# Encoder layer with attention, gated long convolution and squared-ReLU MLP

A Trainium2 kernel in Tile, and a series of changes to it. Each change is traced through the code, then its result is given.

The kernel projects normalised tokens, runs attention beside an FFT-style long convolution, mixes both through an output projection and applies an MLP, with most large matmuls computed by `mm3` from high and low F32R parts. In `mix`, a loop over 16 token tiles keeps three in flight: `products` for the current tile, `squared`, `normed` and `turned` for `old`, and `taken` for `older`. `taken` moves the transposed tiles into `k.sa` (two slots) and `k.sb` (one slot), and queues closures in `sums` that form the Winograd operand sums and send them to `k.ml` or `k.mo_d`. `add_up` and `split` drain the lists `sums` and `splits` a few items per iteration, so the place of each call sets the code order of those instructions. Tracked dependencies between tile accesses supply the semaphores, and `in_order` keeps code order on the PE, DVE, Activation and Pool engines.

## The inputs

The reference program's inputs, by name, type and shape:

~~~text
x: float32 [1, 2048, 1024]
norm1_g: float32 [1, 1024]
w_in: float32 [1, 1024, 2304]
q_norm_g: float32 [1, 64]
k_norm_g: float32 [1, 64]
hy_conv_w: float32 [1, 3, 1536]
hy_conv_b: float32 [1, 1536]
filt_w1: float32 [1, 33, 64]
filt_b1: float32 [1, 64]
filt_w2: float32 [1, 64, 64]
filt_b2: float32 [1, 64]
filt_w3: float32 [1, 64, 64]
filt_b3: float32 [1, 64]
filt_w4: float32 [1, 64, 2048]
filt_freq: float32 [1, 64]
filt_deltas: float32 [1, 2048]
hy_skip_d: float32 [1, 2, 512]
attn_out_g: float32 [1, 512]
hy_out_g: float32 [1, 512]
w_out: float32 [1, 1024, 1024]
norm2_g: float32 [1, 1024]
w_mlp_in: float32 [1, 1024, 4096]
w_mlp_out: float32 [1, 4096, 1024]
final_g: float32 [1024]
~~~

## The kernel

This version passes the check below. Parts that the changes do not touch are left out, as marked.

~~~python
import math
from contextlib import ExitStack
from itertools import chain, islice
import numpy as np
import concourse.bass as bass
import concourse.tile as tile
from concourse import mybir
from concourse.masks import make_identity
F32 = mybir.dt.float32
F32R = mybir.dt.float32r
I32 = mybir.dt.int32
AF = mybir.ActivationFunctionType
ALU = mybir.AluOpType
AX = mybir.AxisListType
PSUM = bass.MemoryType.PSUM
DRAM = bass.MemoryType.DRAM
P = 128
SEQ = 2048
DM = 1024
NT = SEQ // P
ND = DM // P
HD = 64
NQ = 8
NKV = 2
G = NQ // NKV
QW = NQ * HD
HYW = 512
DFF = 4096
NF = DFF // 256
EPS = 1e-6
RSQRT_BITS = float(0x5F3759DF)
def f32(ap):
    return ap.bitcast(F32)
class Ctx:
    pass
def setup(tc, ctx, a):
# ... lines 37 to 39 left out
    k.cpool = ctx.enter_context(tc.tile_pool(name="cpool", bufs=1))
    k.dram = ctx.enter_context(tc.tile_pool(name="dram", bufs=1, space=DRAM))
    k.ident = k.cpool.tile([P, P], F32, name="ident")
    make_identity(nc, k.ident)
    k.identr = k.cpool.tile([P, P], F32R, name="identr")
    nc.vector.tensor_copy(out=k.identr[:], in_=k.ident[:])
    k.norm = k.cpool.tile([P, 4], F32, name="norm")
    aligned(k.cpool, 64)
    k.q_d = k.dram.tile([NQ, P, SEQ], F32, name="q_d")
    k.k_d = k.dram.tile([NKV, 2, P, SEQ], F32, name="k_d")
    k.v_d = k.dram.tile([NT, P, NKV, HD], F32, name="v_d")
    k.aT_d = k.dram.tile([2, DM, SEQ], F32, name="aT_d")
    k.att_d = k.dram.tile([SEQ, QW], F32, name="att_d")
    k.h_d = k.dram.tile([SEQ, DM], F32, name="h_d")
    k.taps_d = k.dram.tile([2, HYW, 2 * SEQ], F32, name="taps_d")
    k.F_d = k.dram.tile([2, 17, P, 2, HYW], F32, name="F_d")
    k.z_d = k.dram.tile([HYW, SEQ], F32, name="z_d")
    k.zp_d = k.dram.tile([2, HYW, SEQ], F32, name="zp_d")
    k.n2_d = k.dram.tile([HYW], F32, name="n2_d")
    k.uw_d = k.dram.tile([3 * HYW // P, P, 2, ND, P], F32, name="uw_d")
    k.h2_d = k.dram.tile([SEQ, DM], F32, name="h2_d")
    k.mo_d = k.dram.tile([7, P, 4, 512], F32, name="mo_d")
    k.H_d = k.dram.tile([7, NF, 2, P, 512], F32, name="H_d")
    k.u_d = k.dram.tile([3 * HYW, SEQ], F32, name="u_d")
    return k
def aligned(pool, n):
    pool.tile([P, n // 4], F32, name="gap", bufs=1)
def sbuf(k, name, bufs=1, **kw):
    return k.tc.tile_pool(name=name, bufs=bufs, reuse_waits="tile", **kw)
class Banks:
    def __init__(self, k, name, single, double=()):
        self.bufs = {**dict(single), **dict(double)}
        self.double = dict(double)
        assert sum(self.bufs.values()) + sum(self.double.values()) <= 8
        self.cm = k.tc.tile_pool(name=name, bufs=1, space=PSUM, reuse_waits="tile")
    def __enter__(self):
        self.pool = self.cm.__enter__()
        return self
    def __exit__(self, *e):
        return self.cm.__exit__(*e)
    def get(self, tag, name, dtype=F32):
        shape = [P, 2, 512] if tag in self.double else [P, 512]
        return self.pool.tile(shape, dtype, name=name, tag=tag, bufs=self.bufs[tag])
def rstd_steps(k, pool, ssq, n, width, name, got):
    nc = k.nc
    y = pool.tile([P, width], F32, name=name + "y")
    r = pool.tile([P, width], F32, name=name, bufs=2)
    e = pool.tile([P, width], F32, name=name + "e")
# ... lines 88 to 94 left out
    nc.vector.scalar_tensor_tensor(out=r[:], in0=e[:], scalar=1.5, in1=r[:], op0=ALU.add, op1=ALU.mult)
    got.append(r)
def rstd_from_root(*args):
    got = []
    pump(rstd_steps(*args, got), 3)
    return got[0]
def spaced(gen, n):
    for i, _ in enumerate(gen):
        yield
        if i % n == n - 1:
            yield
# ... lines 106 to 113 left out
def in_order(tc):
    e = mybir.EngineType
    return tc.manual_schedule(engines={e.PE, e.DVE, e.Activation, e.Pool})
def pump(gen, n=1):
    for _ in range(n):
        if gen is None or next(gen, "done") == "done":
            return
def mm3(k, out, l_hi, l_lo, r_hi, r_lo, start, stop):
    mm = k.nc.tensor.matmul
    mm(out, l_hi, r_hi, start=start, stop=False)
    mm(out, l_hi, r_lo, start=False, stop=False)
    mm(out, l_lo, r_hi, start=False, stop=stop)
XL, FL = 1, 3
def qkv_proj(k, pa, ps, side):
    nc, a = k.nc, k.a
    x, w_in = a["x"][0], a["w_in"][0]
    root = pa.tile([P, 1], F32, name="root", bufs=1)
    nc.vector.memset(root[:], 1.0)
    nc.scalar.activation(out=root[:], in_=root[:], func=AF.Sqrt)
    k.g1 = k.cpool.tile([P, ND], F32, name="g1")
    nc.scalar.dma_start(out=k.g1[:], in_=a["norm1_g"][0].rearrange("(d p) -> p d", p=P),
                        allow_slow_non_contiguous=True)
    unit = pa.tile([P, HD], F32, name="unit", bufs=1)
    nc.gpsimd.memset(unit[:], 0.0)
    nc.gpsimd.memset(unit[:, 0:1], 1.0)
    W = QW + 2 * NKV * HD
    wh = pa.tile([P, ND, W], F32R, name="wh", bufs=1)
    wl = pa.tile([P, ND, W], F32R, name="wl", bufs=1)
    def load_w(c0, c1):
        for d in range(ND):
            raw = pa.tile([P, c1 - c0], F32, name=f"wraw{c0}", bufs=2)
            nc.sync.dma_start(out=raw[:], in_=w_in[d * P:(d + 1) * P, c0:c1])
            nc.scalar.mul(out=wh[:, d, c0:c1], in_=raw[:], mul=k.g1[:, d:d + 1])
            nc.vector.scalar_tensor_tensor(out=wl[:, d, c0:c1], in0=raw[:], scalar=k.g1[:, d:d + 1],
                                           in1=f32(wh[:, d, c0:c1]), op0=ALU.mult, op1=ALU.subtract)
    def load_x(t):
        xt = pa.tile([P, DM], F32, name="xt", bufs=2)
        nc.sync.dma_start(out=xt[:], in_=x[t * P:(t + 1) * P, :])
        return xt
    def normed(t, xt):
        xs = pa.tile([P, DM], F32, name="xs", bufs=XL + 1)
        ssq = pa.tile([P, 1], F32, name="ssq")
        nc.scalar.activation(out=xs[:], in_=xt[:], func=AF.Square, accum_out=ssq[:])
        r = rstd_from_root(k, pa, ssq[:], DM, 1, "rstd")
        nc.scalar.mul(out=xs[:], in_=xt[:], mul=r[:])
        return xs
    def turned(t, xs):
        hi = pa.tile([P, ND, P], F32R, name="ah", bufs=2)
        lo = pa.tile([P, ND, P], F32R, name="al", bufs=2)
        for d0 in range(0, ND, 4):
            tp = ps.get("tp", "tp")
            for d in range(4):
                nc.tensor.transpose(tp[:, d * P:(d + 1) * P], xs[:, (d0 + d) * P:(d0 + d + 1) * P], k.ident[:])
            c = tp[:].rearrange("p (d t) -> p d t", t=P)
            nc.scalar.copy(out=hi[:, d0:d0 + 4], in_=c)
            nc.vector.tensor_sub(out=lo[:, d0:d0 + 4], in0=c, in1=f32(hi[:, d0:d0 + 4]))
        for i, part in enumerate((hi, lo)):
            nc.sync.dma_start(out=k.aT_d[i, :, t * P:(t + 1) * P].rearrange("(d p) t -> p d t", p=P), in_=f32(part[:]))
        return hi, lo
    def project(hi, lo, c0, cw):
        o = ps.get("qk", "qkv")
        for d in range(ND):
            mm3(k, o[:, :cw], hi[:, d], lo[:, d], wh[:, d, c0:c0 + cw], wl[:, d, c0:c0 + cw], d == 0, d == ND - 1)
        return o
    NH = NQ + NKV
    def taken(t, oq, okv):
        y = pa.tile([P, NH, HD], F32, name="y", bufs=2)
        nc.scalar.copy(out=y[:, :NQ], in_=oq[:].rearrange("p (h e) -> p h e", e=HD))
        nc.scalar.copy(out=y[:, NQ:], in_=okv[:, :P].rearrange("p (h e) -> p h e", e=HD))
        v = pa.tile([P, NKV, HD], F32, name="v")
        nc.scalar.copy(out=v[:], in_=okv[:, P:2 * P].rearrange("p (h e) -> p h e", e=HD))
        nc.sync.dma_start(out=k.v_d[t], in_=v[:])
        z = pa.tile([P, NH, HD], F32, name="z", bufs=2)
        nc.scalar.activation(out=z[:, :NQ], in_=oq[:].rearrange("p (h e) -> p h e", e=HD), func=AF.Square)
        nc.scalar.activation(out=z[:, NQ:], in_=okv[:, :P].rearrange("p (h e) -> p h e", e=HD), func=AF.Square)
        cs = pa.tile([P, 2, HD], F32, name="cs", bufs=2)
        nc.sync.dma_start(out=cs[:], in_=a["rope"][t * P:(t + 1) * P])
        for i, s in enumerate((slice(0, NQ), slice(NQ, NH))):
            n = s.stop - s.start
            nc.gpsimd.tensor_mul(out=y[:, s], in0=y[:, s], in1=qkg[:, i:i + 1].to_broadcast([P, n, HD]))
        w = pa.tile([P, NH, HD], F32, name="w", bufs=2)
        nc.gpsimd.tensor_mul(out=w[:], in0=y[:], in1=cs[:, 0:1].to_broadcast([P, NH, HD]))
        return y, z, w, cs
    def norm_rope(t, y, z, w, cs):
        ss = pa.tile([P, NH], F32, name="ss")
# ... lines 199 to 201 left out
        zv = z[:].rearrange("p h (a b e) -> p h a b e", a=2, b=2)
        sv = cs[:, 1].rearrange("p (a b e) -> p a b e", a=2, b=2)
        for ax in range(2):
            for b in range(2):
# ... lines 206 to 209 left out
        hl = pa.tile([P, NH, 2, HD], F32R, name="hl", bufs=FL)
# ... lines 211 to 213 left out
    def twice(hl):
        kk = pa.tile([P, NKV, 2, 2, HD], F32R, name="kk", bufs=FL - 1)
        nc.gpsimd.tensor_copy(out=kk[:, :, :, 0], in_=f32(hl[:, NQ:]))
        nc.gpsimd.tensor_copy(out=kk[:, :, 0, 1], in_=f32(hl[:, NQ:, 0]))
        nc.gpsimd.tensor_copy(out=kk[:, :, 1, 1], in_=unit[:].unsqueeze(1).to_broadcast([P, NKV, HD]))
        return hl, kk
    def finish(t, hl, kk, g):
# ... lines 221 to 224 left out
        qs = pa.tile([P, 4, P], F32R, name="qs", bufs=3)
        nc.scalar.copy(out=qs[:], in_=f32(tp[:]).rearrange("p (h t) -> p h t", t=P))
        ts = slice(t * P, (t + 1) * P)
        if g < 2:
            dst = k.q_d[4 * g:4 * g + 4, :, ts].rearrange("h p t -> p h t")
# ... lines 230 to 237 left out
    qkg = pa.tile([P, 2, HD], F32, name="qkg", bufs=1)
# ... lines 239 to 271 left out
def u_proj(k, pu, ps):
# ... lines 273 to 275 left out
    H, NB = 512, 4
    cw = pu.tile([P, 3, nct], F32, name="cw", bufs=1)
    nc.sync.dma_start(out=cw[:], in_=a["hy_conv_w"][0].rearrange("w (c p) -> p w c", p=P),
                      allow_slow_non_contiguous=True)
    cb = pu.tile([P, nct], F32, name="cb", bufs=1)
    nc.sync.dma_start(out=cb[:], in_=a["hy_conv_b"][0].rearrange("(c p) -> p c", p=P),
                      allow_slow_non_contiguous=True)
    edge = pu.tile([P, nct, 2], F32, name="edge", bufs=1)
    aligned(pu, 64)
    def load_a(b, d):
        t = pu.tile([P, 2, H], F32R, name="aT", bufs=ND)
        nc.sync.dma_start(out=f32(t[:]), in_=k.aT_d[:, d * P:(d + 1) * P, b * H:(b + 1) * H].rearrange("a p t -> p a t"))
        return t
    def load_w(b, ct):
        w = pu.tile([P, 2, ND, P], F32R, name="uw", bufs=2)
# ... lines 291 to 294 left out
        raw = pu.tile([P, ND, P], F32, name="uraw", bufs=2)
        nc.sync.dma_start(out=raw[:], in_=w_in[:, c0:c0 + P].rearrange("(d p) c -> p d c", p=P))
        def split():
            for d in range(ND):
                nc.scalar.mul(out=w[:, 0, d], in_=raw[:, d], mul=k.g1[:, d:d + 1])
                if d in UW_VEC:
                    nc.vector.scalar_tensor_tensor(out=w[:, 1, d], in0=raw[:, d], scalar=k.g1[:, d:d + 1],
                                                   in1=f32(w[:, 0, d]), op0=ALU.mult, op1=ALU.subtract)
                else:
                    nc.gpsimd.tensor_mul(out=raw[:, d], in0=raw[:, d], in1=k.g1[:, d:d + 1].to_broadcast([P, P]))
                    nc.gpsimd.tensor_sub(out=w[:, 1, d], in0=raw[:, d], in1=f32(w[:, 0, d]))
                yield
            nc.sync.dma_start(out=k.uw_d[ct], in_=f32(w[:]))
            yield
# ... lines 309 to 313 left out
    for b in range(NB):
        last = b == NB - 1
        for ct in range(nct):
# ... lines 317 to 320 left out
            u = pu.tile([P, H + 3], F32, name="u", bufs=2)
# ... lines 322 to 342 left out
            y = pu.tile([P, H + 1], F32, name="uy", bufs=2)
# ... lines 344 to 350 left out
def load_k(k, pool, kv, b, bufs):
    c = []
    for part in range(2):
        t = pool.tile([P, 512], F32R, name="kt", bufs=bufs)
        k.nc.sync.dma_start(out=f32(t[:]), in_=k.k_d[kv, part, :, b * 512:(b + 1) * 512])
        c.append(t)
    return c
def load_q(k, n):
    kv, t = n // NT, n % NT
    q = k.early.tile([P, G, P], F32R, name="q", bufs=3)
    q2 = k.early.tile([P, G, P], F32R, name="q2", bufs=3)
# ... lines 362 to 365 left out
def load_v(k, pool, half):
    v = pool.tile([P, NT // 2, NKV, HD], F32, name="vt", bufs=1)
    t0 = half * NT // 2
    k.nc.sync.dma_start(out=v[:], in_=k.v_d[t0:t0 + NT // 2].rearrange("t p h e -> p t h e"))
    return v
def attention(k, a1, ps, side):
    nc = k.nc
    fold = a1.tile([P, 96], F32, name="fold", bufs=1)[:, :HD + 1]
# ... lines 374 to 376 left out
    one = a1.tile([P, P], F32, name="one", bufs=1)
    nc.vector.memset(one[:], 1.0)
    ones = a1.tile([P, P], F32R, name="ones", bufs=1)
    nc.vector.tensor_copy(out=ones[:], in_=one[:])
    def peak(u, i):
# ... lines 382 to 384 left out
        if i == 0:
            u.top = a1.tile([P, G, 4], F32, name="top", bufs=2)
        nc.vector.tensor_reduce(out=u.top[:, h, b:b + 1], in_=s[:], axis=AX.X, op=ALU.max, negate=True)
        if i == 15:
            low = a1.tile([P, 16], F32, name="low", bufs=2)[:, :G]
            nc.vector.tensor_reduce(out=low, in_=u.top[:], axis=AX.X, op=ALU.min)
            u.diag = a1.tile([P, G, P], F32R, name="diag", bufs=2)
            nc.vector.tensor_mul(out=u.diag[:], in0=k.ident[:].unsqueeze(1).to_broadcast([P, G, P]),
                                 in1=low.unsqueeze(2).to_broadcast([P, G, P]))
    def shift(u):
        s = ps.get("sc", "sh")
        nc.tensor.matmul(s[:], ones[:], u.diag[:].rearrange("p h t -> p (h t)"), start=True, stop=True)
        nc.scalar.copy(out=u.q2[HD:], in_=s[HD:].rearrange("p (h t) -> p h t", t=P))
    def weights(u, j):
        s = ps.get("st", "st")
        b, c = j // 4, slice(j % 4 * P, (j % 4 + 1) * P)
        hi, lo = kt[u.kv, b]
        nc.tensor.matmul(s[:], lo[:, c], u.q2[:].rearrange("p h t -> p (h t)"), start=True, stop=False)
        nc.tensor.matmul(s[:], hi[:, c], u.q[:].rearrange("p h t -> p (h t)"), start=False, stop=True)
        p = a1.tile([P, 512], F32, name="p", bufs=PB)
        nc.scalar.activation(out=p[:], in_=s[:], func=AF.Exp)
        if j == 0:
            u.p0 = p
            u.sum = a1.tile([P, 512], F32, name="sum", bufs=2)
        elif j < 15:
            nc.gpsimd.tensor_add(out=u.sum[:], in0=u.p0[:] if j == 1 else u.sum[:], in1=p[:])
        else:
            u.os = [a1.tile([P, 512], F32, name="os", bufs=OSB) for i in range(2)]
            for i in range(2):
                rows = slice(i * HD, (i + 1) * HD)
                nc.gpsimd.tensor_add(out=u.os[i][HD:], in0=u.sum[rows], in1=p[rows])
        return u, j, p
    def weighted(u, j, p):
        if j == 0:
            u.o = ps.get("o", "o")
        cols = slice(j % 2 * HD, (j % 2 + 1) * HD)
        nc.tensor.matmul(u.o[cols], vt[j // 8][:, j % 8, u.kv], p[:], start=j < 2, stop=j > 13)
        if j == 15:
            for i in range(2):
                nc.scalar.copy(out=u.os[i][:HD], in_=u.o[i * HD:(i + 1) * HD])
            u.both = a1.tile([P, 512], F32, name="ob", bufs=1)
            nc.gpsimd.tensor_add(out=u.both[:], in0=u.os[0][:], in1=u.os[1][:])
    def finish(u):
# ... lines 428 to 431 left out
        r = a1.tile([P, 16], F32, name="r", bufs=2)[:, :G]
        nc.vector.reciprocal(out=r, in_=fv[:, :, HD])
        ao = a1.tile([P, G, HD], F32, name="ao", bufs=2)
# ... lines 435 to 437 left out
    def begin(n):
# ... lines 439 to 443 left out
        if n == 0:
            vt.append(load_v(k, a1, 1))
        if 0 < n < NT and n % 3 == 0 and n // 3 <= 3:
            kt[1, n // 3 - 1] = load_k(k, a1, 1, n // 3 - 1, 10)
# ... lines 448 to 456 left out
    for step in range(-AHEAD, total + FIN + 1):
        if 0 <= step < total:
            hold.append(weights(units[step // 16], step % 16))
        if step == 16 * NT - 12:
            kt[1, 3] = load_k(k, k.early, 1, 3, 4)
        i = step + AHEAD
        if i < total:
            if i % 16 == 0:
                units.append(begin(i // 16))
            peak(units[i // 16], i % 16)
        if i >= SH + 16 and (i - SH) % 16 == 0 and i - SH <= total:
# ... lines 468 to 483 left out
LAG, RUN = 2, 8
AHEAD = 22
SH = 2
PB = 14
RATE = 1.0
MA, MB = 1, 6
START = 0
FIN = 3
OSB = 2
UW_VEC = 0, 1, 2, 3, 4, 5, 6, 7
NOP = 8
NRAW = 4
def mix_weights(k, pool, part):
    nc, a = k.nc, k.a
    wo, raws = [], []
    for c in range(4):
        r0 = (4 * part + c) * P
        raw = pool.tile([P, DM], F32, name="oraw", tag="raw", bufs=NRAW)
        (nc.scalar if part else nc.sync).dma_start(out=raw[:], in_=a["w_out"][0, r0:r0 + P, :])
        raws.append(raw)
    yield
    for c, raw in enumerate(raws):
        g = k.go[:, 4 * part + c:4 * part + c + 1]
        hi, lo = (k.wa.tile([P, DM], F32R, name="wo", tag="op", bufs=NOP) for _ in range(2))
        nc.scalar.mul(out=hi[:], in_=raw[:], mul=g)
        nc.vector.scalar_tensor_tensor(out=lo[:], in0=raw[:], scalar=g, in1=f32(hi[:]),
                                       op0=ALU.mult, op1=ALU.subtract)
        wo.append((hi, lo))
        yield wo
def mix_setup(k, pool):
    nc, a = k.nc, k.a
    k.go = k.wa.tile([P, 8], F32, name="go")
# ... lines 516 to 520 left out
    k.hssq = k.wa.tile([P, NT], F32, name="hssq")
# ... lines 522 to 524 left out
def operand_parts(k, src):
    hi = k.wa.tile([P, 4, P], F32R, name="oh", bufs=2)
    lo = k.wa.tile([P, 4, P], F32R, name="ol", bufs=2)
    k.nc.scalar.copy(out=hi[:], in_=src)
    k.nc.vector.tensor_sub(out=lo[:], in0=src, in1=f32(hi[:]))
    return hi, lo
def att_operands(k, ps, t, got):
    nc = k.nc
    ax = k.wa.tile([P, QW], F32, name="mx", bufs=2)
# ... lines 534 to 536 left out
    sq = k.wa.tile([P, 4, P], F32, name="sq")
    ssq = k.wa.tile([P, 16], F32, name="assq", bufs=2)[:, :1]
# ... lines 539 to 542 left out
    yield
    got.extend(operand_parts(k, tp[:].rearrange("p (c t) -> p c t", t=P)))
    yield from rstd_steps(k, k.wa, ssq, QW, 1, "ar", got)
def hy_load(k, n, t):
    first = n < 2
    parts = []
    for i in range(2):
        name = "mx" if n % 3 == 2 else ("oh", "ol")[i]
        p = k.wa.tile([P, 4, P], F32R, name=name, bufs=2)
        src = k.zp_d[i, :, t * P:(t + 1) * P].rearrange("(c p) t -> p c t", p=P)
        for c in range(4 if first else 1):
            cs = slice(c, c + 1) if first else slice(0, 4)
            k.nc.sync.dma_start(out=f32(p[:, cs]), in_=src[:, cs])
        parts.append(p)
    return parts
def project(k, ps, j, h, wo, hi, lo, r):
    d = ps.get("s", "op")
    js = slice(j * 512, (j + 1) * 512)
    for c in range(4):
        mm3(k, d[:], hi[:, c], lo[:, c], wo[c][0][:, js], wo[c][1][:, js], c == 0, c == 3)
        yield
    k.nc.vector.scalar_tensor_tensor(out=h, in0=d[:], scalar=r[:], in1=h, op0=ALU.mult, op1=ALU.add)
def att_part(k, pool, ps, ts):
# ... lines 566 to 568 left out
    for i, t in enumerate(ts):
        nxt = []
        steps = att_operands(k, ps, ts[i + 1], nxt) if i + 1 < len(ts) else iter(())
        for j in range(2):
            at = slice(t * P, (t + 1) * P), slice(j * 512, (j + 1) * 512)
            h = pool.tile([P, 512], F32, name="h", bufs=HB)
            nc.sync.dma_start(out=h[:], in_=x[at])
# ... lines 576 to 580 left out
CYCLE = (5, 1), (1, 0), (2, 0), (3, 1), (6, 0), (4, 1), (7, 0)
USES = 1, 2, 6, 7, 5, 3, 4
def products(n):
    return [(i - back, p) for i in range(n + 1) for p, back in CYCLE if 0 <= i - back < n]
def left_sums(engine, s1, s2, s3, s4, a11, a12, a21, a22):
    engine.tensor_add(out=s1, in0=a21, in1=a22)
    engine.tensor_sub(out=s2, in0=s1, in1=a11)
    engine.tensor_sub(out=s3, in0=a11, in1=a21)
    engine.tensor_sub(out=s4, in0=a12, in1=s2)
def right_sums(engine, t1, t2, t3, b11, b12, b22):
    engine.tensor_sub(out=t1, in0=b12, in1=b11)
    engine.tensor_sub(out=t2, in0=b22, in1=t1)
    engine.tensor_sub(out=t3, in0=b22, in1=b12)
M_SLOT = {1: 0, 2: 1, 3: 3, 4: 6, 5: 4, 6: 5, 7: 2}
def mix(k, mo, pool, ps, wo, mlp):
    nc, a = k.nc, k.a
    g2 = pool.tile([P, ND], F32, name="g2", bufs=1)
    nc.scalar.dma_start(out=g2[:], in_=a["norm2_g"][0].rearrange("(d p) -> p d", p=P), allow_slow_non_contiguous=True)
    k.mh, k.ml = ([mo.tile([P, 4, 512], F32R, name=f"m{part}{i}", bufs=1) for i in range(7)] for part in "hl")
# ... lines 600 to 602 left out
    def load(n):
        u = Ctx()
        u.n, u.t, u.order = n, tiles[n], order[n]
        u.h = pool.tile([P, DM], F32, name="h", bufs=3)
# ... lines 607 to 609 left out
        return u
    def products(u, j, cs):
        if u.d is None:
            u.d = [ps.get("s", "op") for _ in range(2)]
        js = slice(j * 512, (j + 1) * 512)
        for c in cs:
            mm3(k, u.d[j][:], u.parts[0][:, c], u.parts[1][:, c], wo[c][0][:, js], wo[c][1][:, js], c == 0, c == 3)
    def added(u, j):
        js = slice(j * 512, (j + 1) * 512)
        nc.vector.scalar_tensor_tensor(out=u.h[:, js], in0=u.d[j][:], scalar=hr[:, u.t:u.t + 1], in1=u.h[:, js],
                                       op0=ALU.mult, op1=ALU.add)
    def squared(u):
        nc.scalar.activation(out=u.m[:], in_=u.h[:], func=AF.Square, scale=DM ** -0.5, accum_out=u.ssq[:])
    def room(u):
        u.m = mo.tile([P, DM], F32, name="m", tag="raw", bufs=NRAW)
        u.ssq = pool.tile([P, 1], F32, name="r2s", bufs=2)
    def normed(u):
        nc.sync.dma_start(out=k.h2_d[u.t * P:(u.t + 1) * P, :], in_=u.h[:])
        y, r, e = (pool.tile([P, 1], F32, name=f"r2{x}", bufs=2) for x in "yre")
        nc.vector.tensor_scalar(out=y[:], in0=u.ssq[:], scalar1=EPS, scalar2=None, op0=ALU.add)
        nc.scalar.activation(out=e[:], in_=y[:], func=AF.Sqrt)
        nc.vector.reciprocal(out=r[:], in_=e[:])
        nc.vector.tensor_mul(out=e[:], in0=r[:], in1=r[:])
        nc.vector.scalar_tensor_tensor(out=e[:], in0=e[:], scalar=-0.5, in1=y[:], op0=ALU.mult, op1=ALU.mult)
        nc.vector.scalar_tensor_tensor(out=r[:], in0=e[:], scalar=1.5, in1=r[:], op0=ALU.add, op1=ALU.mult)
        nc.vector.tensor_scalar_mul(out=u.m[:, :512], in0=u.h[:, :512], scalar1=r[:])
        nc.scalar.mul(out=u.m[:, 512:], in_=u.h[:, 512:], mul=r[:])
    def turned(u):
        u.tp = ps.get("x", "mt")
        for c in range(2):
            for d in range(4):
                nc.tensor.transpose(u.tp[:, c, d * P:(d + 1) * P], u.m[:, (4 * c + d) * P:(4 * c + d + 1) * P],
                                    k.ident[:])
    def taken(u):
        half, i, s = u.order
        cs = slice(i * P, (i + 1) * P)
        if s == 0:
            k.sa = pool.tile([P, 2, 4, P], F32, name="sa", bufs=2)
        else:
            k.sb = pool.tile([P, 5, 4, P], F32, name="sb", bufs=1)
        b = k.sb if s else k.sa
        for c in range(2):
            for d in range(4):
                nc.scalar.mul(out=b[:, c, d], in_=u.tp[:, c, d * P:(d + 1) * P], mul=g2[:, 4 * c + d:4 * c + d + 1])
        if s:
            op = [k.sa[:, 0], k.sa[:, 1]] + [k.sb[:, j] for j in range(5)]
            b11, b21, b12, b22, t1, t2, t4 = op
            engine = nc.gpsimd if half and i == 3 else nc.vector
            def keep(*js):
                for j in js:
                    dst = k.mo_d[j, :, :, cs] if half else f32(k.ml[j][:, :, cs])
                    nc.sync.dma_start(out=dst, in_=op[j])
            def sub(out, in0, in1, *js):
                engine.tensor_sub(out=out, in0=in0, in1=in1)
                keep(*js)
            keep(0, 1)
            sums.append(lambda: sub(t1, b12, b11, 4))
            sums.append(lambda: sub(t2, b22, t1, 5, 3))
            sums.append(lambda: sub(b12, b22, b12, 2))
            sums.append(lambda: sub(t4, b21, t2, 6))
            if not half:
                sums.append(lambda: splits.extend((j, cs) for j in (0, 1, 5, 3, 4, 2, 6)))
    def add_up(n):
        for _ in range(min(n, len(sums))):
            sums.pop(0)()
    def split(n):
        for _ in range(min(n, len(splits))):
            j, cs = splits.pop(0)
            hi, lo = k.mh[j][:, :, cs], k.ml[j][:, :, cs]
            nc.scalar.copy(out=hi, in_=f32(lo))
            nc.vector.tensor_sub(out=lo, in0=f32(lo), in1=f32(hi))
    sums, splits = [], []
    queue = [load(0), load(1)]
    old = older = None
    for n in range(NT):
        u = queue.pop(0)
        if n + 2 < NT:
            queue.append(load(n + 2))
        if n == NT - 2:
            next(mlp)
# ... lines 690 to 698 left out
                products(u, j, (3,))
        elif n < NT - 1:
            for j in range(2):
                products(u, j, range(4))
        else:
            for c in range(4):
                for j in range(2):
                    products(u, j, (c,))
        if old:
            added(old, 1)
            squared(old)
            add_up(3)
            normed(old)
            if older:
                taken(older)
            turned(old)
        room(u)
        if n < NT - 1:
            added(u, 0)
            split(3)
        older, old = old, u
    add_up(99)
    split(99)
    next(mlp)
    for j in range(2):
        added(old, j)
    squared(old)
    add_up(99)
    normed(old)
    taken(older)
    turned(old)
    taken(old)
    add_up(99)
LEAD = 5
def mlp_in(k, mo, ps):
    nc, a = k.nc, k.a
    NB = 2 * DFF // 256
    raws, sums, ops, blk = {}, {}, {}, {}
    k.mi = None
    def load(n):
        raws[n] = []
        for i in range(2):
            raw = mo.tile([P, ND, P], F32, name="w1raw", tag="raw", bufs=NRAW)
            f0 = n % (NB // 2) * 256 + i * P
            nc.sync.dma_start(out=raw[:], in_=a["w_mlp_in"][0, :, f0:f0 + P].rearrange("(d p) f -> p d f", p=P))
            raws[n].append(raw)
    def prepare(n, p):
        if p == 6 and n == 0:
            load(1)
        if p == 1:
            q = {f"{r + 1}{c + 1}": raws[n][r][:, 4 * c:4 * c + 4] for r in range(2) for c in range(2)}
            sums[n] = {1: q["11"], 2: q["12"], 4: q["22"], 0: q}
        if p == 6:
            t = [k.mi.tile([P, 4, P], F32, name=f"ws{i}", bufs=1 + (i == 3))[:] for i in range(4)]
            q = sums[n][0]
            left_sums(nc.gpsimd if n else nc.vector, *t, q["11"], q["12"], q["21"], q["22"])
            sums[n].update({3: t[3], 5: t[0], 6: t[1], 7: t[2]})
        op = k.wa.tile([P, 2, 4, P], F32R, name="wop", tag="op", bufs=NOP)
        nc.scalar.copy(out=op[:, 0], in_=sums[n][p])
        nc.vector.tensor_sub(out=op[:, 1], in0=sums[n][p], in1=f32(op[:, 0]))
        ops[n, p] = op
        if p == 4 and n + 2 < NB:
            load(n + 2)
    def right(p):
        j = M_SLOT[p]
        nc.sync.dma_start(out=f32(k.ml[j][:]), in_=k.mo_d[j])
        nc.scalar.copy(out=k.mh[j][:], in_=f32(k.ml[j][:]))
        nc.vector.tensor_sub(out=k.ml[j][:], in0=f32(k.ml[j][:]), in1=f32(k.mh[j][:]))
    def tile(name, bufs):
        return k.mi.tile([P, 512], F32, name=name, bufs=bufs)
    def extra(name, tag, bufs):
        return k.wa.tile([P, 512], F32, name=name, tag=tag, bufs=bufs)
    def add(x, u, name="r", bufs=4, t=None):
        t = t or tile(name, bufs)
        nc.vector.tensor_add(out=t[:], in0=x, in1=u[:])
        return t
    def keep(n, p, t):
        half, f = n // (NB // 2), n % (NB // 2)
        nc.sync.dma_start(out=k.H_d[p - 1, f, half], in_=t[:])
    def square(t, vector):
        if vector:
            nc.vector.scalar_tensor_tensor(out=t[:], in0=t[:], scalar=0.0, in1=t[:], op0=ALU.max, op1=ALU.mult)
        else:
            nc.scalar.activation(out=t[:], in_=t[:], func=AF.Relu)
            nc.gpsimd.tensor_mul(out=t[:], in0=t[:], in1=t[:])
    def bank(p):
        return ps.get("x", "g")[:, 0] if p in (7, 3) else ps.get("s", "g")[:]
    def product(n, p):
        op, j, g = ops.pop((n, p)), M_SLOT[p], bank(p)
        for c in range(4):
            mm3(k, g, op[:, 0, c], op[:, 1, c], k.mh[j][:, c], k.ml[j][:, c], c == 0, c == 3)
        return g
# ... lines 791 to 794 left out
    for x in seq[:2]:
        prepare(*x)
        early.append(product(*x))
    yield
    for x in seq[2:LEAD]:
# ... lines 800 to 842 left out
OUT_ORDER = 1, 6, 7, 4, 2, 5, 3
def mlp_out(k, pool, ps):
# ... lines 845 to 848 left out
    for t in range(8):
        hs[0, t] = pool.tile([P, DM], F32, name="hs0", bufs=8)
    k.gf = pool.tile([P, DM], F32, name="gf", bufs=1)
    held = {"o": [pool.tile([P, DM], F32, name="o", bufs=4)], "wr": [], "ah": [], "x": [], "bh": [], "ar": []}
    def get(name, shape, bufs, dtype=F32):
        if held[name]:
            return held[name].pop()
        return pool.tile(shape, dtype, name=name, bufs=bufs)
    def raw_w():
        return get("wr", [P, 512], WRB)
    def kept():
        return get("x", [P, 512], 2 * NF)
    def parts_h():
        return get("ah", [P, 2, DM], 3, F32R)
    def parts_w():
        return get("bh", [P, 2, 512], 3, F32R)
    def raw_h():
        return get("ar", [P, DM], 3)
    for name, new in ("wr", raw_w), ("ah", parts_h):
        held[name] = [new()]
    for t in range(8):
        hs[1, t] = pool.tile([P, DM], F32, name="hs1", bufs=8)
# ... lines 871 to 873 left out
    def load_w(t, r, c, f, queue=nc.sync):
        queue.dma_start(out=t[:], in_=w_out[r, f, :, c * 512:(c + 1) * 512])
        return t
# ... lines 877 to 896 left out
    def split_w(out, src):
        nc.scalar.copy(out=out[0], in_=src)
        nc.vector.tensor_sub(out=out[1], in0=src, in1=f32(out[0]))
    def prepare(i):
# ... lines 901 to 923 left out
        if not i:
            for g in range(2):
                s = slice(g * 512, (g + 1) * 512)
                nc.scalar.copy(out=h[:, 0, s], in_=raw[:, s])
                nc.vector.tensor_sub(out=h[:, 1, s], in0=raw[:, s], in1=f32(h[:, 0, s]))
        if p == 5:
            x, = last[f]
            last[f] = [pool.tile([P, 512], F32R, name="x", bufs=2 * NF)[:] for part in range(2)]
            split_w(last[f], x[:])
    def load_hs(s, t):
        r0 = t // 4 * DM + s * 512 + t % 4 * P
        nc.sync.dma_start(out=hs[s, t][:], in_=k.h2_d[r0:r0 + P, :])
    def done(p, t, y):
        def add(engine, s, c, x):
            h = hs[s, t][:, c * 512:(c + 1) * 512]
            engine.tensor_add(out=h, in0=x[:], in1=h)
# ... lines 940 to 953 left out
    def final(s, t):
        h = hs[s, t]
        o = get("o", [P, DM], 4)
        ssq = pool.tile([P, 1], F32, name="fs", bufs=2)
# ... lines 958 to 990 left out
OLOAD, OPREP = 3, 2
WRB = 4
MAGIC = 1.5 * 2.0 ** 23
TWO_PI = (6.28125, 0.0019353071795864769)
PI_IN = 3.1415925
def sin_argument(k, pool, ps, bias, freq):
    nc = k.nc
    x = pool.tile([P, 512], F32, name="sx", bufs=6)
    n = pool.tile([P, 512], F32, name="sn", bufs=2)
# ... lines 1000 to 1007 left out
FH = 64
def filter_hidden(k, f1, ps):
    nc, a = k.nc, k.a
    H = FH
    w1 = f1.tile([66, P], F32, name="w1")
    w2 = f1.tile([P, P], F32, name="w2")
    w3 = f1.tile([P, 2, P], F32, name="w3")
    fb = f1.tile([P, 3], F32, name="fb")
    fr = f1.tile([P, 1], F32, name="fr")
    for t in (w1, w2, w3):
        nc.gpsimd.memset(t[:], 0.0)
    for i in range(2):
        h = slice(i * H, (i + 1) * H)
        nc.sync.dma_start(out=w1[33 * i:33 * (i + 1), h], in_=a["filt_w1"][0])
        nc.sync.dma_start(out=w2[h, h], in_=a["filt_w2"][0])
# ... lines 1023 to 1028 left out
    def sines(args):
        for x in args:
            nc.scalar.activation(out=x[:], in_=x[:], func=AF.Sin)
        return args
    def argument(lhsT, rhs, bias):
        o = ps.get("fl", "fo")
        nc.tensor.matmul(o[:], lhsT, rhs, start=True, stop=True)
        return sin_argument(k, f1, o[:], bias, fr[:])
    args = []
    for b in range(4):
        z = f1.tile([66, 512], F32, name="z", bufs=2)
        nc.sync.dma_start(out=z[:], in_=a["zT"][:, b * 512:(b + 1) * 512])
        args.append(argument(w1[:], z[:], fb[:, 0:1]))
        yield
    hid = sines(args)
    args = []
    for b in range(4):
        args.append(argument(w2[:], hid[b][:], fb[:, 1:2]))
        yield
    hid = sines(args)
    for b0 in range(0, 4, 2):
        args = []
        for b in (b0, b0 + 1):
            for i in range(2):
                args.append(argument(w3[:, i], hid[b][:], fb[:, 2:3]))
                yield
        for n, h3 in enumerate(sines(args)):
            b, i = b0 + n // 2, n % 2
            s = slice(b * 512, (b + 1) * 512)
            nc.scalar.copy(out=k.hc[:, i, s], in_=h3[:])
            nc.vector.tensor_sub(out=k.hc[H:, i, s], in0=h3[H:], in1=f32(k.hc[H:, i, s]))
def filter_taps(k, f1, ps):
    nc, a = k.nc, k.a
    w4h = f1.tile([P, 4, HYW], F32R, name="w4h")
    w4l = f1.tile([P, 4, HYW], F32R, name="w4l")
    for c in range(4):
        w4 = f1.tile([P, HYW], F32, name="w4", tag="taps", bufs=3)
# ... lines 1066 to 1069 left out
    dl = f1.tile([P, 16], F32, name="dl")
    nc.sync.dma_start(out=dl[:], in_=a["filt_deltas"][0].rearrange("(c p) -> p c", p=P),
                      allow_slow_non_contiguous=True)
    dn = f1.tile([P, 16], F32, name="dn")
    nc.vector.tensor_scalar_mul(out=dn[:], in0=dl[:], scalar1=-1.0)
    nc.vector.tensor_tensor(out=dn[:], in0=dn[:], in1=dl[:], op=ALU.min)
    ab = f1.tile([P, 2, 4, 8], F32, name="ab")
    first = f1.tile([P, 2, 4], F32, name="first")
    skip = f1.tile([P, 2, 4], F32, name="skip")
    nc.sync.dma_start(out=skip[:], in_=a["hy_skip_d"][0].rearrange("o (c p) -> p o c", p=P),
                      allow_slow_non_contiguous=True)
    for b in range(4):
        s = slice(b * 512, (b + 1) * 512)
        for i in range(2):
            tr = f1.tile([P, 512], F32, name="tr", bufs=2)
            nc.sync.dma_start(out=tr[:], in_=a["trow"][i:i + 1, s].to_broadcast([P, 512]))
            for o in range(2):
                for ct in range(4):
                    ci = o * 8 + i * 4 + ct
                    cs = slice(ct * P, (ct + 1) * P)
                    ex = f1.tile([P, 512], F32, name="ex", bufs=2)
                    nc.scalar.activation(out=ex[:], in_=tr[:], func=AF.Exp, scale=dn[:, ci:ci + 1])
                    d = ps.get("u", "ft")
                    for part, w in enumerate((w4h, w4l)):
                        nc.tensor.matmul(d[:], w[:, o * 2 + i, cs], k.hc[:, i, s], start=part == 0, stop=part == 1)
                    tp = f1.tile([P, 512], F32, name="taps", bufs=3)
                    nc.vector.tensor_mul(out=tp[:], in0=d[:], in1=ex[:])
                    if i == 1 and b == 0:
                        nc.vector.memset(tp[:, 0:1], 0.0)
                    if i == 0 and b == 0:
                        nc.vector.tensor_copy(out=first[:, o, ct:ct + 1], in_=tp[:, 0:1])
                    nc.sync.dma_start(out=k.taps_d[o, cs, i * SEQ + b * 512:i * SEQ + (b + 1) * 512], in_=tp[:])
                    nc.scalar.activation(out=ex[:], in_=tp[:], func=AF.Abs,
                                         accum_out=ab[:, o, ct, 4 * i + b:4 * i + b + 1])
                    yield
    total = f1.tile([P, 2, 4], F32, name="total")
# ... lines 1106 to 1115 left out
TB = 3
FEED_F, FEED_C, HB = (6, 5), (3, 4), 3
HF = P // 2
EDGES = 0, 16
class Tables:
    def __init__(self, k, pool, half):
        self.k, self.pool, self.half = k, pool, half
        self.keys = [*EDGES, *range(1, 16)]
        self.ready = {}
        for _ in EDGES:
            self.ahead()
    def ahead(self):
# ... lines 1128 to 1130 left out
        if k1 in EDGES:
            t = self.pool.tile([P, 2, P], F32, name=f"te{half}", bufs=2)
            nc.sync.dma_start(out=t[:], in_=self.k.a["dft_edges"][half, k1 // 16])
        else:
            t = self.pool.tile([P, 1, P], F32, name=f"tw{half}", bufs=TB)
            nc.sync.dma_start(out=t[:, 0], in_=self.k.a["dft_turns"][half, k1 - 1])
        self.ready[k1] = t
def blocks(ap):
    return ap.rearrange("c t -> (c t)").rearrange("(g p m) -> p g m", p=P, m=P)
class Feed:
    def __init__(self, k, name, table, src, engines, bufs, wait=0):
# ... lines 1142 to 1145 left out
        self.table = self.mem.tile([P, table.shape[1]], F32, name="table")
# ... lines 1147 to 1152 left out
    def fill(self, fold=True):
        more = True
        while more:
            more = False
            if self.loaded < self.limit and self.loaded - self.folded < self.xb:
                view, gb = self.src[self.loaded]
                x = self.mem.tile([P, 4, P], F32, name="x", bufs=self.xb)
                self.k.nc.sync.dma_start(out=x[:], in_=view[:, 4 * gb:4 * gb + 4])
                self.x.append(x)
                self.loaded += 1
                more = True
            if fold and self.x and self.folded - self.used < self.eb - 1:
                self.e.append(self.fold(self.x.pop(0)))
                self.folded += 1
                more = True
    def fold(self, x):
        engine = self.engines[self.folded % len(self.engines)](self.k.nc)
        e = self.mem.tile([P, 4, P], F32, name="e", bufs=self.eb)
# ... lines 1171 to 1174 left out
    def get(self):
        self.fill()
        self.used += 1
        return self.e.pop(0)
    def close(self):
        self.pool.__exit__(None, None, None)
def unload(k, A, s, n):
# ... lines 1182 to 1184 left out
    src = s[:].rearrange("p (k r c) -> p k r c", r=2, c=4)
    copy, scale = ((nc.scalar.copy, nc.scalar.mul), (nc.vector.tensor_copy, nc.vector.tensor_scalar_mul))[n % 2]
    copy(to[:HF].rearrange("p g m -> p (g m)"), s[:HF])
    copy(dst[HF:, :, 0], src[HF:, :, 1])
    scale(dst[HF:, :, 1], src[HF:, :, 0], -1.0)
def by_freq(ap):
    return ap.rearrange("p g (f c) -> p f g c", c=4)
def fwd_dft(k, ps, tables, Af, j):
    res = []
    for i, k1 in enumerate(EDGES if j == 0 else (j,)):
        t = tables.ready.pop(k1)
        d = ps.get("x", "X")
        for ri in range(2):
            m, at = (ri, i ^ ri) if j == 0 else (0, ri)
            k.nc.tensor.matmul(d[:, ri], t[:, m], Af[:, 2 * j + at], start=True, stop=True)
        res.append((k1, d))
    return res
def taps_ahead(k, ps):
    with sbuf(k, "ft", side="right") as ft:
        yield from filter_taps(k, ft, ps)
    k.feed = Feed(k, "tx", k.a["dft_taps"], [k.taps_d[0], k.taps_d[1]], FOLD, FEED_F)
def filter_dft(k, g1, ps, side):
    nc, a = k.nc, k.a
    A = g1.tile([P, P, P], F32, name="A")[:]
    Af = by_freq(A)
    rot = g1.tile([P, 17, 3], F32, name="rot")
    nc.scalar.dma_start(out=rot[:], in_=a["dft_shift"])
    for o in range(2):
# ... lines 1213 to 1229 left out
        for j in range(16):
            tables.ahead()
            for k1, d in fwd_dft(k, ps, tables, Af, j):
                f = g1.tile([P, 2, HYW], F32, name="F", bufs=3)
                nc.scalar.mul(out=f[:], in_=d[:], mul=rot[:, k1, 0:1])
                for ri in range(2):
                    nc.vector.scalar_tensor_tensor(out=f[:, ri], in0=d[:, 1 - ri], scalar=rot[:, k1, 1 + ri:2 + ri],
# ... lines 1237 to 1239 left out
def vec(nc):
    return nc.vector
def gps(nc):
    return nc.gpsimd
FOLD = gps, vec, gps, gps
PUMP_F = 6, 2
FB = 6
FOLD_C = 8
PUMP_C = 4, 1, 3, 1
def hy_sums(k, cz):
    nc = k.nc
    n2 = cz.tile([P, HYW // 8], F32, name="n2")
# ... lines 1252 to 1255 left out
    mask = cz.tile([P, NT], F32, name="mask")
    nc.vector.tensor_reduce(out=mask[:], in_=k.ident[:].rearrange("p (c j) -> p j c", j=NT), axis=AX.X, op=ALU.add)
    sel = cz.tile([P, HYW // 8, NT], F32, name="sel")
# ... lines 1259 to 1262 left out
def conv(k, o, c1, ps, side):
# ... lines 1264 to 1268 left out
    A = c1.tile([P, P, P], F32, name="A")[:]
    Af = by_freq(A)
    for gb in range(16):
# ... lines 1272 to 1274 left out
        for b in range(2):
            s = ps.get("s", "cs")
            for g in range(2):
                nc.tensor.matmul(s[:, g * 256:(g + 1) * 256], e[:, 2 * b + g], k.feed.table[:], start=True, stop=True)
            unload(k, A, s, 2 * gb + b)
    k.feed.fill()
    def product(k1, d):
        F = c1.tile([P, 2, HYW], F32, name="F", bufs=FB)
        y = F[:]
        nc.sync.dma_start(out=y, in_=k.F_d[o, k1])
        t2 = c1.tile([P, 2, HYW], F32, name="t2", bufs=2)
# ... lines 1286 to 1293 left out
    def put(f, s):
        nc.scalar.copy(out=Af[:, f], in_=s[:].rearrange("p (g c) -> p g c", c=4))
# ... lines 1296 to 1310 left out
    for j in range(16):
# ... lines 1312 to 1314 left out
        got = [product(*x) for x in fwd_dft(k, ps, fwd, Af, j)]
        hold.append((j, [product_sums(*x) for x in got]))
        if len(hold) > 2:
            inverse(*hold.pop(0))
# ... lines 1319 to 1323 left out
    def turned(gb):
        b = c1.tile([P, 2, 512], F32, name="b", bufs=2)
        for half in range(2):
            tp = ps.get("s", "bt")
            for g in range(4):
                nc.tensor.transpose(tp[:, g * P:(g + 1) * P], A[:, (4 * gb + g) * 2 + half], k.ident[:])
            nc.scalar.copy(out=b[:, half], in_=tp[:])
        return b[:].rearrange("p h (g q m) -> p h q g m", q=2, m=HF)
    d4 = c1.tile([P, 2, 2, P], F32, name="d4")
# ... lines 1333 to 1340 left out
    def parts(gb, z, z2, hl):
        nc.scalar.activation(out=z2, in_=z, func=AF.Square)
        squares.append((gb, z2))
        nc.vector.tensor_sub(out=hl[:, 1], in0=z, in1=f32(hl[:, 0]))
        for i in range(2):
            nc.sync.dma_start(out=dst[i][:, 4 * gb:4 * gb + 4], in_=f32(hl[:, i]))
    def ssq_add(to, gb, z2):
        for g in range(4):
            nc.tensor.matmul(to[:, :NT], z2[:, g], sel[:, 4 * gb + g], start=g == 0, stop=g == 3)
        nc.vector.tensor_add(out=k.hssq[:], in0=to[:, :NT], in1=k.hssq[:])
    nxt = turned(0)
    for gb in range(16):
# ... lines 1353 to 1357 left out
        both = c1.tile([P, 2, HYW], F32, name="both", tag="F", bufs=FB)
# ... lines 1359 to 1367 left out
        odd = c1.tile([P, 2, HYW], F32, name="odd", tag="t2", bufs=2)[:, 0, :4 * HF].rearrange("p (g m) -> p g m", m=HF)
# ... lines 1369 to 1377 left out
        hl = cz.tile([P, 2, 4, P], F32R, name="zp", bufs=3)
# ... lines 1379 to 1393 left out
def filter_positions():
    p = np.arange(SEQ)
    q = (SEQ - p) % SEQ
    return p, q
# ... lines 1398 to 1407 left out
def packed(n1, k1ri):
    k1, im = (k1ri // 2, k1ri % 2) if k1ri > 1 else (16 * k1ri, 0)
    return 2.0 * np.pi * ((n1 * k1) % 32) / 32.0, im, k1
def dft_tables():
# ... lines 1412 to 1437 left out
    for f in range(17):
        cs, sn = np.cos(at * ang[f]), np.sin(at * ang[f])
        if f in EDGES:
            i = f // 16
            edges[0, i, :HF, 0], edges[0, i, HF:, 1] = cs, (-sn if i else sn)
            edges[1, i, :, 0, :HF], edges[1, i, :, 1, HF:] = cs.T, sn.T
        else:
            turns[0, f - 1] = np.concatenate([cs, sn])
            turns[1, f - 1] = turns[0, f - 1].T
    shift = np.stack([np.cos(63.5 * ang), np.sin(63.5 * ang), -np.sin(63.5 * ang)], -1).transpose(1, 0, 2)
# ... lines 1448 to 1450 left out
def rope_table():
    row = np.repeat(np.arange(SEQ // 64, dtype=np.float32), 64)
    col = np.tile(np.arange(64, dtype=np.float32), SEQ // 64)
# ... lines 1454 to 1466 left out
def constants():
    z, t = filter_features()
    return {"rope": rope_table(), "zT": z, "trow": t, **dft_tables()}
INPUTS = ["x", "norm1_g", "w_in", "q_norm_g", "k_norm_g", "hy_conv_w", "hy_conv_b", "filt_w1", "filt_b1",
          "filt_w2", "filt_b2", "filt_w3", "filt_b3", "filt_w4", "filt_freq", "filt_deltas", "hy_skip_d",
          "attn_out_g", "hy_out_g", "w_out", "norm2_g", "w_mlp_in", "w_mlp_out", "final_g"]
def encoder_layer(tc, a):
    with ExitStack() as ctx:
        k = setup(tc, ctx, a)
        with sbuf(k, "hid") as hid, sbuf(k, "early") as k.early:
            k.hc = hid.tile([P, 2, SEQ], F32R, name="hc")
# ... lines 1478 to 1503 left out
def kernel(**inputs):
# ... lines 1505 to 1510 left out
    for name, v in given.items():
        arrays[f"in_{name}"] = v
        a[name] = nc.dram_tensor(f"in_{name}", v.shape, mybir.dt.from_np(v.dtype), kind="ExternalInput").ap()
    a["out"] = nc.dram_tensor("out", (1, SEQ, DM), F32, kind="ExternalOutput").ap()
# ... lines 1515 to 1519 left out
~~~

## The check

Each version is built for the chip and then run in the instruction-level simulator with its race detector on. The run must end, and the outputs must be finite and agree with the reference within bounds. A version can fail by a data race (a PSUM bank conflict among them), a semaphore race, a deadlock, NaN or inf, wrong values, a read of memory that it has not written, or a refusal by the build. The simulator fills memory that was never written with NaN and refuses most reads of bytes that still belong to an earlier tile. Tile gives a tile its slot at its first write; tiles of one tag take their slots in the order in which the code first writes them, while other ready work may be reordered; a deadlock over slots is found when the kernel is built.

## Change 1, to the kernel above

~~~diff
--- before.py
+++ after.py
@@ -707,7 +707,7 @@
         if old:
             added(old, 1)
             squared(old)
-            add_up(3)
+            add_up(2)
             normed(old)
             if older:
                 taken(older)
@@ -717,7 +717,6 @@
             added(u, 0)
             split(3)
         older, old = old, u
-    add_up(99)
     split(99)
     next(mlp)
     for j in range(2):
~~~

The change lowers the per-iteration drain in `mix` from `add_up(3)` to `add_up(2)` and removes the `add_up(99)` between the tile loop and `split(99)`. Two things are to be checked: whether every queued `sub` that reads a `k.sb` tile is issued before `taken` writes the next tile into that single slot, and whether every `splits.extend` entry has run before `split(99)` and the following `next(mlp)`.

`taken` runs on `older`, two tiles behind, and a tile with `s` equal to 1 fills the single `sb` slot: tiles 1, 3 and 5 at `n` = 3, 5 and 7. Each of these half-0 pairs queues five items, four `sub` calls and the `splits.extend` lambda, while two `add_up(2)` calls pop four. At `n` = 4 and 5 tile 1's subs go and its lambda stays. At `n` = 6 and 7 that lambda and tile 3's first three subs go. `sub(t4, b21, t2, 6)` of tile 3 is still queued when `taken` writes tile 5's `k.sb`.

For `split(99)`, the four half-0 pairs queue 20 items, and twelve calls from `n` = 4 to 15 can pop 24, so that place is covered.

At `n` = 7 Activation stops at the first `nc.scalar.mul` into the new `sb`, because tile 3 holds one slot of one. Its release needs the `t4` sub on DVE, issued at `n` = 8. Ahead of it on DVE stands the `tensor_sub` of `split(3)`, which needs a `nc.scalar.copy` queued behind the blocked mul. `in_order` lets neither engine pass, so the circle is closed.

Verdict: it deadlocks.

Result: the version deadlocked.

~~~text
DeadlockException: Deadlock detected!
Tile sb_16514 (needed by I-16515, InstActivation from kernel.py::653) is waiting for a slot of tag 'sb' (without tag= or offset=, a tile's tag is its name) of pool 'mx' (bufs=1); all of that tag's slots are held by sb_16365.
Tile h_16543 (needed by I-16544, InstDMACopy from kernel.py::607) is waiting for a slot of tag 'h' (without tag= or offset=, a tile's tag is its name) of pool 'mx' (bufs=3); all of that tag's slots are held by h_16315, h_16388, h_16463.
Tile oh_16700 (needed by I-16701, InstDMACopy from kernel.py::555) is waiting for a slot of tag 'oh' (without tag= or offset=, a tile's tag is its name) of pool 'wa' (bufs=2); all of that tag's slots are held by oh_16465, oh_16545.
[cut]
~~~

## Change 2, to the kernel above

~~~diff
--- before.py
+++ after.py
@@ -717,7 +717,6 @@
             added(u, 0)
             split(3)
         older, old = old, u
-    add_up(99)
     split(99)
     next(mlp)
     for j in range(2):
~~~

The change removes the `add_up(99)` between the tile loop of `mix` and `split(99)`, so sums still queued there are issued by the next `add_up(99)`, after `squared(old)`. Two things are to be checked: whether `splits` holds every entry for `k.mh` and `k.ml` when `split(99)` runs, and whether the remaining sums are issued before `taken` next writes the slot of `k.sb`.

The last half-0 pair ends with tile 7, which `taken` handles at `n` = 9. Its five queued items go three at `n` = 10 and two at `n` = 11, so the four `splits.extend` lambdas run at `n` = 5, 7, 9 and 11 and supply 28 entries. `split(3)` runs in each iteration from 5 to 14, ten calls with room for 30, and entry 28 goes at `n` = 14. `split(99)` finds nothing left, and the `next(mlp)` after it follows every split of `k.mh` and `k.ml` in `mix`; the earlier `next(mlp)` at `n` = 14 stands where it did.

At `n` = 15 `taken` handles tile 13 and queues four subs of half 1, without a lambda. Between there and the `add_up(99)` after `squared(old)`, `mix` makes no `taken` call, so nothing asks for the `sb` slot. That call issues all four subs. Then `taken(older)` writes only a new `k.sa`, which has two slots, and `taken(old)` for tile 15 writes `k.sb`. The delayed `keep` transfers go to `k.mo_d`, not to the `k.mh` and `k.ml` that `product` multiplies. Each access to the old tile precedes the slot's next writer.

Verdict: it passes the check.

Result: the version passed the check.

## Change 3, to the kernel above

~~~diff
--- before.py
+++ after.py
@@ -632,8 +632,9 @@
         nc.vector.tensor_mul(out=e[:], in0=r[:], in1=r[:])
         nc.vector.scalar_tensor_tensor(out=e[:], in0=e[:], scalar=-0.5, in1=y[:], op0=ALU.mult, op1=ALU.mult)
         nc.vector.scalar_tensor_tensor(out=r[:], in0=e[:], scalar=1.5, in1=r[:], op0=ALU.add, op1=ALU.mult)
-        nc.vector.tensor_scalar_mul(out=u.m[:, :512], in0=u.h[:, :512], scalar1=r[:])
-        nc.scalar.mul(out=u.m[:, 512:], in_=u.h[:, 512:], mul=r[:])
+        for j in range(2):
+            js = slice(j * 512, (j + 1) * 512)
+            nc.vector.tensor_scalar_mul(out=u.m[:, js], in0=u.h[:, js], scalar1=r[:])
     def turned(u):
         u.tp = ps.get("x", "mt")
         for c in range(2):
~~~

The change makes `normed` scale both halves of `u.h` into `u.m` with `nc.vector.tensor_scalar_mul`, where the second half used `nc.scalar.mul`. Two things are to be checked: whether the vector writes of `u.m` are ordered after the Square activation in `squared` and before the transposes in `turned`, and whether the two `js` slices with `r` give every column the same scaling as before.

`squared` has Activation write the whole of `u.m` and put the sum into `u.ssq` through `accum_out`. In `normed`, `y` reads `u.ssq`, `e` is the Sqrt of `y`, and `r` is built from both. Each `tensor_scalar_mul` reads `r`, so it depends on that Square through data, and overwriting `u.m` adds a tracked write-after-write edge. `turned` comes later in the code and transposes eight 128-column slices of `u.m`, each a tracked read of one of the two vector writes. The first half already ran on DVE behind the same chain, so DVE gains no new wait on another engine, and the counts of `add_up` and of slots are untouched.

The slices are `0:512` and `512:1024`, which together are `DM` columns, with none missed or repeated. Both take `scalar1=r[:]`, a [P, 1] operand. By the Trainium skill, "VectorE: DVE Perf Modes", such an operand is read per partition and the engine computes in FP32. "ScalarE: Activation LUTs" gives FP32 for the engine it replaces. Both halves are therefore `u.h` times the row's `r`.

Verdict: it passes the check.

Result: the version passed the check.

## Change 4, on top of change 2

~~~diff
--- before.py
+++ after.py
@@ -668,7 +668,7 @@
             sums.append(lambda: sub(b12, b22, b12, 2))
             sums.append(lambda: sub(t4, b21, t2, 6))
             if not half:
-                sums.append(lambda: splits.extend((j, cs) for j in (0, 1, 5, 3, 4, 2, 6)))
+                splits.extend((j, cs) for j in (0, 1, 5, 3, 4, 2, 6))
     def add_up(n):
         for _ in range(min(n, len(sums))):
             sums.pop(0)()
@@ -707,7 +707,7 @@
         if old:
             added(old, 1)
             squared(old)
-            add_up(3)
+            add_up(2)
             normed(old)
             if older:
                 taken(older)
~~~

The change makes `taken` extend `splits` directly instead of through a lambda queued in `sums`, and lowers the loop's `add_up(3)` to `add_up(2)`. Two things are to be checked: whether each `k.ml[j]` column block is written by its `keep` before `split` reads it, and whether all sums reading `k.sb` are issued before `taken` writes that slot again.

At `n` = 3 `taken` handles tile 1, the first with `s` equal to 1. It calls `keep(0, 1)` at once, so the transfers into `k.ml[0]` and `k.ml[1]` are issued. Block 5 is sent only inside the queued `sub(t2, b22, t1, 5, 3)`, the second item of `sums`. `splits` now receives `(0, 1, 5, 3, 4, 2, 6)` immediately, and `split(3)` at the end of the same iteration takes entries 0, 1 and 5. For 5 it issues `nc.scalar.copy(out=hi, in_=f32(lo))` on `k.ml[5]`, while the next `add_up(2)` comes at `n` = 4. The read stands before the write in the code, so tracking can only order the transfer after it.

The `k.sb` count holds. A pair now queues four items, two `add_up(2)` calls pop four before the next `s` = 1 tile, and tile 13's four go at the `add_up(99)` after `squared(old)`.

The copy therefore reads bytes of `k.ml[5]` that nothing has filled, where an earlier tile lay. On a chip `k.mh[5]` would take that leftover data, so the fault is real.

Verdict: it reads memory that it has not written, or goes out of bounds.

Result: the version read memory that it had not written, or went out of bounds.

~~~text
RuntimeError: Attempt to read data for sbuf tensor ml5_15988 (id: 2370) accessed memory that's potentially conflicting with
  - t2_15281 (line 1284, 
~~~

## Change 5, to the kernel above

~~~diff
--- before.py
+++ after.py
@@ -668,7 +668,7 @@
             sums.append(lambda: sub(b12, b22, b12, 2))
             sums.append(lambda: sub(t4, b21, t2, 6))
             if not half:
-                sums.append(lambda: splits.extend((j, cs) for j in (0, 1, 5, 3, 4, 2, 6)))
+                splits.extend((j, cs) for j in (0, 1, 5, 3, 4, 2, 6))
     def add_up(n):
         for _ in range(min(n, len(sums))):
             sums.pop(0)()
@@ -707,7 +707,7 @@
         if old:
             added(old, 1)
             squared(old)
-            add_up(3)
+            add_up(2)
             normed(old)
             if older:
                 taken(older)
~~~

The change has `taken` put its entries into `splits` at once rather than as a last queued item of `sums`, and the loop calls `add_up(2)` in place of `add_up(3)`. Two things are to be checked: whether the queued sums drain before `taken` refills the single `k.sb` slot, and whether `split` reads each block of `k.ml` only after the `keep` transfer that fills it.

A pair now queues four `sub` items, since the `splits.extend` entry has left `sums`. Tile 1 is taken at `n` = 3 and tile 3 at `n` = 5. The `add_up(2)` calls at `n` = 4 and 5 both precede `taken` in their iterations, so they issue two and two, and no sub on the old `k.sb` is left when the slot is refilled. Tile 13's four subs go at the `add_up(99)` after the loop. The slot is safe.

`split` walks the entries in the order `(0, 1, 5, 3, 4, 2, 6)`. Inside `taken` only `keep(0, 1)` runs directly. Block 5 of `k.ml` is sent by `sub(t2, b22, t1, 5, 3)`, second in the queue and issued at `n` = 4. Yet `split(3)` at the end of `n` = 3 already pops 0, 1 and 5, and its `nc.scalar.copy` reads `k.ml[5]`.

No write of that block precedes the read in the code, so no dependency can make the read wait for one. It finds bytes left from an earlier tile. A chip would likewise copy stale data into `k.mh[5]`.

Verdict: it reads memory that it has not written, or goes out of bounds.

Result: the version read memory that it had not written, or went out of bounds.

~~~text
RuntimeError: Attempt to read data for sbuf tensor ml5_15988 (id: 2370) accessed memory that's potentially conflicting with
  - t2_15281 (line 1285, 
~~~
